# A change to a kernel

A Trainium2 kernel in raw Bass. Each change is traced through the code before it is run; then its result is given, and at the end why.

## The inputs

From the reference program:

~~~python
D_MODEL = 1024
BATCH = 1
SEQ = 1024
DEPTH = 1
DEC_BATCH = 8
DEC_SEQ = 1
PAST_LEN = 8192
PAGE_SIZE = 128
CONV_WIDTH = 3
CONV_A_WIDTH = D_MODEL // 2
SSM_WIDTH = D_MODEL // 2
SSM_GROUP = 16
SSM_GROUPS = SSM_WIDTH // SSM_GROUP
SSM_STATE = 64
D_FF = 2816
PLE_DIM = 256
NORM_EPS = 1e-6
DT_MIN = 1e-3
DT_MAX = 1e-1
IN_PROJ_WIDTH = 3 * CONV_A_WIDTH + SSM_WIDTH + 2 * D_MODEL
SPLITS = (CONV_A_WIDTH, 2 * CONV_A_WIDTH, 3 * CONV_A_WIDTH,
          3 * CONV_A_WIDTH + SSM_WIDTH, 3 * CONV_A_WIDTH + SSM_WIDTH + D_MODEL)
kernel_name = "hybrid_shortconv_s5_convffn_step"
~~~

The reference program's inputs, by name, type and shape:

~~~text
x_prompt: float32 [1, 1024, 1024]
x_sample: float32 [8, 1, 1024]
p_prompt: float32 [1, 1, 1024, 256]
p_sample: float32 [1, 8, 1, 256]
state_conv_a: float32 [1, 8, 2, 512]
state_ssm_re: float32 [1, 8, 32, 64]
state_ssm_im: float32 [1, 8, 32, 64]
state_ffn_conv: float32 [1, 8, 2, 2816]
norm_mix: float32 [1, 1024]
w_in: float32 [1, 1024, 4096]
conv_a_w: float32 [1, 3, 512]
conv_a_b: float32 [1, 512]
w_out_a: float32 [1, 512, 1024]
log_dt: float32 [1, 32]
lam_re: float32 [1, 32, 64]
lam_im: float32 [1, 32, 64]
b_re: float32 [1, 32, 64, 16]
b_im: float32 [1, 32, 64, 16]
c_re: float32 [1, 32, 16, 64]
c_im: float32 [1, 32, 16, 64]
d_skip: float32 [1, 512]
w_glu_a: float32 [1, 512, 1024]
w_glu_b: float32 [1, 512, 1024]
w_o: float32 [1, 1024, 1024]
norm_ffn: float32 [1, 1024]
w_up: float32 [1, 1024, 5632]
ffn_conv_w: float32 [1, 3, 2816]
ffn_conv_b: float32 [1, 2816]
w_down: float32 [1, 2816, 1024]
norm_ple: float32 [1, 1024]
w_ple_gate: float32 [1, 1024, 1024]
w_ple: float32 [1, 256, 1024]
norm_final: float32 [1024]
~~~

## The kernel

This version passes the check below. Parts that the changes do not touch are left out, as marked.

~~~python
import math
from contextlib import ExitStack
import concourse.bass as bass
from concourse import mybir
F32 = mybir.dt.float32
F32R = mybir.dt.float32r
I32 = mybir.dt.int32
ALU = mybir.AluOpType
ACT = mybir.ActivationFunctionType
P = 128
D = 1024
SEQ = 1024
# ... lines 13 to 16 left out
DT = D // P
CA = D // 2
CT = CA // P
# ... lines 20 to 25 left out
UCOL = (0, 384, 768, T)
NOUT = 6
G = 32
NJ = G // 2
HG = 16
NS = 64
CH = 8
NC = SEQ // CH
NBLK = NC // CH
UC = NC + NB
UW = NC + 2 * NB
SW = 2 * NB + NC
EPS = 1e-6
def A_POW(k, c):
    return 2 * k + c
COEF = 2 * (CH + 1)
NPOW1 = COEF + 2
def A_CHUNK(i, c):
    return NPOW1 + 2 * (i - 1) + c
def A_BLOCK(r, c):
    return A_CHUNK(CH, c) if r == 0 else A_CHUNK(CH, 1) + 1 + 2 * (r - 1) + c
NPOW = A_BLOCK(3, 1) + 1
K_MIX, K_FFN, K_PLE, K_CAW, K_CAB, K_DSK, K_FW, K_FB = 0, 8, 16, 24, 36, 40, 44, 110
NK1, NK2 = 44, 88
IN_H, IN_B, IN_C, IN_U, IN_GA, IN_GS = 0, 4, 8, 12, 16, 24
N_U, N_P2, G_P2 = 0, 4, 4
N_P3, G_P3 = 16, 16
N_P4, G_P4 = 32, 32
N_P5, G_P5 = 56, 48
NO = 2 * DT
N_P7, G_P7 = N_P5 + NO, G_P5 + NO
HT = T // 2
H0 = 256
ACC0 = 2 * DT - 1
KH = DT // 2
NW = 7
UP_SLOT = (6, 4, 0, 2)
UP_RUN = (0, 2, 0, 1, 3, 2, 3)
X_A11, X_S3, X_A12, X_S2, X_S1, X_A22, X_S4 = range(7)
KD = FT // 2
ND = 7 * KD
NU = 7 * FT
NA = 4
DN_BANK = (4, 6, 0, 2)
DN_FRESH = (0, 1, 5)
A11, A12, A21, A22 = range(4)
UP0 = (0, 2, 6, 4, 1, 3, 5)
X_HI = (X_A11, X_A12, X_S3, X_S2, X_S1, X_A22, X_S4)
X_LO = (X_A11, X_A12, X_S3, X_S2, X_S1, X_A22, X_S4)
D_P2, D_P1, D_P6, D_P7, D_P4, D_P5, D_P3 = range(7)
T_1, T_3, T_4, T_2 = range(4)
DN_A = (A12, A11, A11, None, A22, A21, A12)
DN_C = (A11, A11, A12, A22, A21, A22, A12)
M_VEC = 0
M_CT = 1
M_RS = (3, 4)
M_CB, M_S0 = 5, 7
M_AP = (6, 8)
M_W1 = 9
M_G = M_W1 + 8
def M_IN(q):
    return M_G + 4 + 4 * q
# ... lines 88 to 93 stand in the diff
        n, each = 16 * (g // 2 + 1), 16
    elif g < G_P5:
        n, each = 16 * (G_P4 // 2) + 32 * ((g - G_P4) // 2 + 1), 32
    else:
        n, each = 16 * (G_P4 // 2) + 32 * DT + 16 * ((g - G_P5) // 2 + 1), 16
    return n if i is None else n + i * (each * per_trip // 2)
class _Steps:
    def __init__(self, eng, sem):
        self.eng, self.sem, self.n, self.i, self.per = eng, sem, 0, None, 0
    def link(self, ins):
        ins.then_inc(self.sem, 1)
        self.n += 1
        self.eng.wait_ge(self.sem, self.n if self.i is None else self.i * self.per + self.n)
    def enter(self, i, per):
        self.i, self.per, self.start = i, per, self.n
    def leave(self, trips):
        assert self.n - self.start == self.per, (self.n - self.start, self.per)
        self.n = self.start + trips * self.per
        self.i = None
def decoder_step(nc, a, out):
    ctx = ExitStack()
    with ctx:
        def sem(name):
            return ctx.enter_context(nc.semaphore(name))
        base = (nc.sbuf_base + 31) // 32 * 32
        TB4 = 4 * T
        A0 = base
        B0 = A0 + 16 * TB4
        C0 = B0 + 8 * TB4
        D0 = C0 + 8 * TB4
        E0 = D0 + 8 * TB4
        def at(name, shape, off, dt=F32):
            return nc.alloc_sbuf_tensor_at(name, shape, dt, offset=off)
        XH = at("XH", [P, DT * T], A0, F32R)
        XL = at("XL", [P, DT * T], A0 + 8 * TB4, F32R)
        XLo = A0 + 8 * TB4
        VA1 = at("VEC1", [NK1, P], XLo + 4 * (7 * T + UCOL[2]))
        VA2 = at("VEC2", [NK2, P], XLo + 4 * (7 * T + UCOL[2]) + 512)
        CN = at("CN", [P, 2, 4, 2, NS], E0 + TB4 + 24576 + TB4)
        CBN = at("CBN", [2 * NB, CA + FF], B0 + 16384)
        S0N = at("S0N", [NB, 2, NJ * P], B0)
        def unit(n):
            return A0 + int(n * TB4)
        OUTT = [at(f"OUTT{i}", [P, D], unit(16) + 4096 * i) for i in range(NOUT)]
        SQA = at("SQA", [P, T], unit(30))
        PB = [at(f"PB{m}", [P, T], unit(31 if m in (0, 7) else 15 + m)) for m in range(DT)]
        GFC = at("GFC", [P, DT], E0 + 4 * TB4 + 26144)
        RT = at("RT", [P, 2, 12], E0 + 4 * TB4 + 26176)
        XN = at("XN", [P, DT, D], B0)
        W1T = at("W1T", [P, 2, NJ, CH * HG], B0)
        MT = at("MT", [P, NJ * (CH + 1) * HG], B0 + 16384)
        BB = at("BB", [P, 2, NJ, HG], B0 + 16384 + 9216)
        VA = at("VA", [P, 2 * CT * T], B0, F32R)
        TL = at("TL", [P, DT * T], B0, F32R)
        SST = at("SST", [NB + 1, 2 * NJ * P], unit(8))
        OST = at("OST", [NB + 2, CA + FF], unit(8) + 16384)
        YH = at("YH", [P, DT * T], unit(0), F32R)
        YL = at("YL", [P, DT * T], unit(22), F32R)
        PH = at("PH", [P, PT * T], unit(0), F32R)
        PL = at("PL", [P, PT * T], unit(2), F32R)
        PHW = at("PHW", [P, 2 * D], unit(4), F32R)
# ... lines 155 to 191 left out
        S = at("S", [P, NJ, 2, SW], D0)
# ... lines 193 to 253 left out
        s_md = sem("s_md")
# ... lines 255 to 287 left out
        s_ul = [sem(f"s_ul{q}") for q in range(CT)]
# ... lines 289 to 293 left out
        s_sc = [sem(f"s_sc{q}") for q in range(CT)]
# ... lines 295 to 368 left out
        def xbank(t, half):
            return PS[:, ((6, 7), (2, 5))[t % 2][half], :]
# ... lines 371 to 464 left out
        def _(sp):
# ... lines 466 to 506 left out
            sp.dma_start(S0N[:, 0, :], a["state_ssm_re"][0].rearrange("b g p -> b (g p)")).then_inc(s_s0n, 16)
            sp.dma_start(S0N[:, 1, :], a["state_ssm_im"][0].rearrange("b g p -> b (g p)")).then_inc(s_s0n, 16)
            for r in range(2):
                sp.wait_ge(s_xe[r], DT + 1)
            sp.dma_start(xscr.rearrange("m p t -> p m t"), XT[:, :].rearrange("p (m t) -> p m t", t=T)).then_inc(s_xsp, 16)
            def conv_group(g):
                q, part = divmod(g - G_P2, 3)
                sp.wait_ge(s_wl, g - 1)
                load(g % 2, tiles_of(win, (IN_H, IN_C, IN_B)[part] + q))
            def load_u(q, U):
                src = uscr[q * P:(q + 1) * P, :].rearrange("(g h) t -> h g t", h=HG)
                for r in range(CH):
                    i = CH - 1 - r
                    sp.dma_start(U[r * HG:(r + 1) * HG, :, NB:NB + NC], src[:, :, i * NC:(i + 1) * NC]).then_inc(s_ul[q], 16)
                sp.dma_start(U[0:HG, :, 0:NB], src[:, :, SEQ:T]).then_inc(s_ul[q], 16)
                sp.dma_start(U[P - HG:P, :, NB + NC:UW], src[:, :, SEQ:T]).then_inc(s_ul[q], 16)
            def states_turn(q):
                sp.wait_ge(s_scan, q + 1)
                sp.dma_start(sscr[q], S[:, 4 * q:4 * q + 4, :, 0:UC]).then_inc(s_sst, 16)
                sp.wait_ge(s_sst, 16 * (q + 1))
                for c in range(2):
                    for two in range(2):
                        rows = SC[q][c * NS:(c + 1) * NS, :, :].rearrange("n (j two) u -> n two j u", two=2)[:, two]
                        sp.dma_start(rows, sscr[q, two * NS:(two + 1) * NS, :, c, :]).then_inc(s_sc[q], 16)
            conv_group(G_P2)
            conv_group(G_P2 + 1)
            sp.wait_ge(s_uz, 1)
            for q in (0, 1):
                sp.wait_ge(s_us[q], 32)
                load_u(q, UU[q])
            conv_group(G_P2 + 2)
            conv_group(G_P2 + 3)
            sp.wait_ge(s_uz, 2)
            sp.wait_ge(s_us[2], 32)
            load_u(2, UU[2])
            conv_group(G_P2 + 4)
            sp.wait_ge(s_us[3], 32)
            load_u(3, UU[3])
            conv_group(G_P2 + 5)
            conv_group(G_P2 + 6)
            sp.wait_ge(s_w2, 1)
            sp.dma_start(w2scr, W2[:, :, :, HG:HG + P]).then_inc(s_w2s, 16)
            conv_group(G_P2 + 7)
            sp.wait_ge(s_mf, M_G + 4)
            sp.wait_ge(s_z, 1)
            for r in range(CH):
                i = CH - 1 - r
                for two in range(2):
                    rows = TO[r * HG:(r + 1) * HG, :, :].rearrange("h (j two) n -> h two j n", two=2)[:, two]
                    sp.dma_start(rows[:, :, i * HG:P], GB[two * HG:(two + 1) * HG, :, 0:P - i * HG]).then_inc(s_to, 16)
            conv_group(G_P2 + 8)
            conv_group(G_P2 + 9)
            sp.wait_ge(s_w2s, 16)
            for c in range(2):
                for two in range(2):
                    rows = WC[c * NS:(c + 1) * NS, :, :].rearrange("n (j two) m -> n two j m", two=2)[:, two]
                    sp.dma_start(rows, w2scr[two * NS:(two + 1) * NS, c, :, :]).then_inc(s_wc, 16)
            conv_group(G_P2 + 10)
            conv_group(G_P2 + 11)
            def gate_load(m, i, j):
                sp.wait_ge(s_wl, i * 4 + (G_P3 + 2 * j - 1))
                load(0, tiles_of(win, m + IN_GA))
# ... lines 569 to 582 stand in the diff
            def y_loads(i):
                for r in range(2):
                    sp.wait_ge(s_y0[r], 32)
                if not isinstance(i, int):
                    for q in range(1, CT):
                        sp.wait_ge(s_ys[q], 64)
                sp.wait_ge(s_yl2, i + 1)
                for g in range(8):
                    sp.dma_start(TA[g * HG:(g + 1) * HG, 0:SEQ].rearrange("h (i c) -> h i c", c=NC),
                                 yscr[i * 8 + g].rearrange("(i h) c -> h i c", h=HG)[:, :, 0:NC]).then_inc(s_yl, 16)
                    sp.dma_start(TA[g * HG:(g + 1) * HG, SEQ:T], yscr[i * 8 + g, 0:HG, NC:UC]).then_inc(s_yl, 16)
                sp.dma_start(TBf[:, :], uscr[bass.ts(i, P), :]).then_inc(s_yl, 16)
            y_loads(0)
            with sp.Fori(1, 4) as i:
                for j in range(2):
                    gate_load(i * 2 + j, i, j)
                    out_load(i * 2 + j, i, j)
                y_loads(i)
            with sp.Fori(0, DT) as m:
                sp.wait_ge(s_wl, m * 2 + (G_P4 - 1))
                load(0, tiles_of(win, m + IN_GS))
                sp.wait_ge(s_wl, m * 2 + G_P4)
                load(1, tiles_of(wgb, m), CT)
                load(1, tiles_of(wga, m), CT, CT)
            def x2_store(n):
                h, m = divmod(n, DT)
                sp.dma_start(x2scr[m, :, h * HT:(h + 1) * HT], x_half(XT, m, h)).then_inc(s_x2[h], 16)
            def wo_load(n):
                sp.wait_ge(s_wl, G_P5 + n - 1)
                load(n % 2, tiles_of(wo, n % DT))
            def xr_load(n):
                h, m = divmod(n, DT)
                sp.dma_start(xr(n), xscr[m, :, h * HT:(h + 1) * HT]).then_inc(s_xr[n % 2], 16)
            def up_load(f):
                if f >= 2:
                    sp.wait_ge(s_wlu, 7 * (f - 1))
                for ab in range(2):
                    sp.dma_start(WU[:, f % 2, ab] if f else WU0[:, ab], tiles_of(wup, f + ab * FT)).then_inc(s_wu[f % 2], 16)
            def p_store(m):
                sp.wait_ge(s_pe, m + 1)
                src = PSTG if m % 2 == 0 else (TA if m == 1 else TC)
                sp.dma_start(pscr[m], src[:, :]).then_inc(s_pp[2 if m == 1 else m % 2], 16)
            def g_store(f):
                sp.wait_ge(s_g, f + 1)
                sp.dma_start(gscr[f], TC[:, :]).then_inc(s_gs, 16)
            def t_load(k):
                b = k % 2
                if k < 2:
                    sp.wait_ge(s_xcd, 7 * KH)
                else:
                    sp.wait_ge(s_tst, 16 * (k - 1))
                for kh in range(2):
                    sp.dma_start(TP[b][:, 2 * kh:2 * kh + 2, :].rearrange("p a n -> p (a n)"), wdn[:, k + kh * KD, :]).then_inc(s_td[b], 16)
            def t_store(k):
                sp.wait_ge(s_tp, 4 * (k + 1))
                sp.dma_start(tscr[k], TP[k % 2][:, :, :]).then_inc(s_tst, 16)
            wo_load(0)
            sp.wait_ge(s_po, N_P5 - 2)
            xr_load(0)
            xr_load(1)
            wo_load(1)
            sp.dma_start(PST[:, :, :], a["p_prompt"][0, 0].rearrange("(t p) d -> p t d", p=P)).then_inc(s_p, 16)
            sp.dma_start(PSS[:, :], a["p_sample"][0, :, 0, :]).then_inc(s_p, 16)
            sp.dma_start(DST[:, :, :], wpl).then_inc(s_p, 16)
# ... lines 647 to 751 left out
            for c, part in enumerate(("re", "im")):
                half = SST[:, c * NJ * P:(c + 1) * NJ * P]
                sp.dma_start(out[f"ssm_{part}_p"][0].rearrange("b g p -> b (g p)"), half[0:1, :]).then_inc(s_so, 16)
                sp.dma_start(out[f"ssm_{part}_s"][0].rearrange("b g p -> b (g p)"), half[1:1 + NB, :]).then_inc(s_so, 16)
# ... lines 756 to 767 left out
        def _(pool):
# ... lines 769 to 803 left out
            pool.wait_ge(s_md, M_IN(CT))
# ... lines 805 to 839 left out
        def _(act):
            own = _Steps(act, s_ac)
            copy = lambda o, i, f=ACT.Copy, **k: nc.scalar.activation(o, i, f, **k)
            def hi(g, slot, n_first, tiles=DT, i=None, per_trip=0):
                act.wait_ge(s_stage[slot], _stage_count(g, i, per_trip))
                if n_first is not None:
                    act.wait_ge(s_po, n_first)
                copy(WH[:, slot * D:slot * D + tiles * P], WST[:, slot, 0:tiles * P]).then_inc(s_wh, 1)
            def evict_misc(k, o, i, **kw):
                act.wait_ge(s_md, k + 1)
# ... lines 850 to 866 left out
            def squares(first, end):
                for t in range(first, end):
# ... lines 869 to 880 left out
            hi(0, 0, None)
            x_evict(2)
            evict_misc(M_VEC, KV[:, :], PS[:, 4, 0:NK1 + NK2])
            act.wait_ge(s_mf, M_VEC + 1)
            split_x(0)
            hi(1, 1, None)
            squares(0, 2)
            for t in range(3, 6):
                x_evict(t)
            split_x(1)
            squares(2, 6)
            for t in range(6, 9):
                x_evict(t)
            split_x(2)
            squares(6, 9)
            act.wait_ge(s_xq, DT + 1)
            copy(SSQ[:, 1, 0:DT + 1], SSQ[:, 0, 0:DT + 1], ACT.Sqrt, bias=EP[:, :], scale=1.0 / D).then_inc(s_xs, 1)
            hi(2, 0, N_U + 1)
            hi(3, 1, N_U + 2)
            act.wait_ge(s_ang, 1)
            copy(CS[:, :, :], KF[:, :, :], ACT.Sin).then_inc(s_sin, 1)
            store_u(0)
            store_u(1)
            def powers(k):
                r0, r1 = ((0, NPOW1), (NPOW1, NPOW))[k]
                evict_misc(M_AP[k], APT[:, r0:r1, :], bank(M_AP[k])[:, 0:(r1 - r0) * NJ].rearrange("p (r j) -> p r j", j=NJ))
            def conv_hi(q, part):
                g = 3 * q + part
                hi(G_P2 + g + 2, g % 2, N_P2 + g + 1)
            def raw_h(q):
                act.wait_ge(s_po, N_P2 + 3 * q + 1)
                if q:
                    act.wait_ge(s_ev, N_P2 + 3 * q)
                else:
                    act.wait_ge(s_us[3], 32)
                copy(v3(TBf[:, :]), set3(N_P2 + 3 * q)).then_inc(s_ev, 1)
            def tap(q):
                act.wait_ge(s_ci, q + 1)
                if q:
                    act.wait_ge(s_vl, q)
                else:
                    act.wait_ge(s_us[2], 32)
                copy(TA[:, :], TBf[:, :], ACT.Identity, scale=KV[:, K_CAW + 2 * CT + q:K_CAW + 2 * CT + q + 1],
                     bias=KV[:, K_CAB + q:K_CAB + q + 1]).then_inc(s_cb, 1)
            hi(4, 0, N_U + 3)
            evict_misc(M_CB, CB[:, :, :], bank(M_CB)[:, 0:(CT + FT) * 16].rearrange("p (t n) -> p t n", n=16))
            store_u(2)
            hi(5, 1, N_P2)
            act.wait_ge(s_xl1, NCH * DT)
            act.wait_ge(s_xsp, 16)
            powers(0)
            store_u(3)
            conv_hi(0, 0)
            evict_misc(M_S0, S0[:, :, :, :], bank(M_S0)[:, 0:256].rearrange("p (c j b) -> p c j b", c=2, b=NB))
            raw_h(0)
            powers(1)
            conv_hi(0, 1)
            tap(0)
            W1f = W1[:, :, :, :].rearrange("p c j n -> p (c j) n")
            for k in range(8):
                evict_misc(M_W1 + k, W1f[:, 4 * k:4 * k + 4, :], bank(M_W1 + k)[:, :].rearrange("p (j n) -> p j n", n=P))
            def evict_states(q):
# ... lines 943 to 951 stand in the diff
                            act.wait_ge(landed, 16)
                    else:
                        yt, landed = SC[q - 1][:, 2 * s:2 * s + 2], s_ys[q]
                    evict_misc(k, yt[:, :, :], bank(k)[:, 0:2 * UC].rearrange("p (g c) -> p g c", c=UC))
                    act.wait_ge(s_mf, k + 1)
                    act.dma_start(yscr[8 * q + 2 * s:8 * q + 2 * s + 2].rearrange("g p c -> p g c"), yt[:, :, :]).then_inc(landed, 16)
            def va_hi(q):
                act.wait_ge(s_ev, N_P2 + 3 * q + 3)
                if q == 0:
                    act.wait_ge(s_bbp, 1)
                if q == 2:
                    act.wait_ge(s_to, 32 * CH)
                copy(tile(VA, VA_HI[q]), TA[:, :]).then_inc(s_vh, 1)
            conv_hi(0, 2)
            conv_hi(1, 0)
            raw_h(1)
            conv_hi(1, 1)
            va_hi(0)
            for k in range(4):
                evict_misc(M_G + k, GB[:, 4 * k:4 * k + 4, :],
                           bank(M_G + k)[0:2 * HG, :].rearrange("p (j n) -> p j n", n=P))
            act.wait_ge(s_w2s, 16)
            for q in range(CT):
                evict_states(q)
            tap(1)
            conv_hi(1, 2)
            va_hi(1)
            conv_hi(2, 0)
            raw_h(2)
            conv_hi(2, 1)
            tap(2)
            conv_hi(2, 2)
            va_hi(2)
            conv_hi(3, 0)
            raw_h(3)
            conv_hi(3, 1)
            tap(3)
            hi(G_P3 + 1, 1, N_P3, CT)
            va_hi(3)
            def tiles_p3(i):
                for j in range(2):
# ... lines 993 to 1002 stand in the diff
                    if first:
                        evict_y(2)
                    if j == 0 or not isinstance(i, int) or i == 0:
                        hi(g + 3, 1, i * 4 + (n + 2), CT, i, 4)
                    if first:
                        evict_y(3)
                act.wait_ge(s_y, i + 1)
                copy(TC[:, 0:SEQ].rearrange("p (b k i) -> p i k b", k=CH, i=CH),
                     TA[:, 0:SEQ].rearrange("p (i k b) -> p i k b", i=CH, k=CH),
                     ACT.Gelu_apprx_tanh).then_inc(s_yg, 1)
                copy(TC[:, SEQ:T], TA[:, SEQ:T], ACT.Gelu_apprx_tanh).then_inc(s_yg, 1)
                act.wait_ge(s_yg, i * 3 + 2)
                if isinstance(i, int) and i == 0:
                    act.wait_ge(s_ys[1], 64)
                copy(tile(YGH, i), TC[:, :]).then_inc(s_yg, 1)
            tiles_p3(0)
            with act.Fori(1, 3) as i:
                tiles_p3(i)
            tiles_p3(3)
            with act.Fori(0, 4) as i:
                for j in range(2):
                    n, g = N_P4 + 3 * j, G_P4 + 2 * j
                    hi(g + 1, 1, i * 6 + n, DT, i, 4)
                    hi(g + 2, 0, i * 6 + (n + 1), DT, i, 4)
                    act.wait_ge(s_ev, i * 6 + (n + 1))
                    copy(TA[:, :], TA[:, :], ACT.Sigmoid).then_inc(s_sg, 1)
                    act.wait_ge(s_po, i * 6 + (n + 2))
                    act.wait_ge(s_tf, i * 2 + (j + 1))
                    copy(v3(TBf[:, :]), set3(n + 1), ACT.Sigmoid).then_inc(s_ev, 1)
                    act.wait_ge(s_tf, i * 2 + (j + 2))
                    copy(tile(TH, i * 2 + j), TA[:, :]).then_inc(s_th, 1)
            def p_hi(k):
                act.wait_ge(s_md, M_PT + k + 1)
                if k < 4:
                    kk, h = divmod(k, 2)
                    copy(PH[:, kk * T + 512 * h:kk * T + 512 * (h + 1)], bank(M_PT + k)[:, :]).then_inc(s_ph, 1)
                else:
                    copy(PH[:, :].rearrange("p (k t) -> p k t", t=T)[:, :, SEQ:T],
                         bank(M_PT + k)[:, 0:2 * NB].rearrange("p (k t) -> p k t", t=NB)).then_inc(s_ph, 1)
            def x_hi(i, k):
                copy(xc(i, 0, k), x_raw(i, k)).then_inc(s_xch, 1)
            def up_hi(f, idx):
                if f == 0:
                    act.wait_ge(s_md, M_PT + 5)
                    act.wait_ge(s_pwl, 2)
                else:
                    act.wait_ge(s_up, 7 * (f - 1) + idx + 1)
                if idx in (0, 2, 6):
                    act.wait_ge(s_wu[f % 2], 32 * (f // 2 + 1))
                else:
                    act.wait_ge(s_ts, 4 * f + ({1: 1, 3: 3, 4: 2, 5: 4} if f else {4: 1, 1: 2, 3: 3, 5: 4})[idx])
                copy(WR[:, idx, 0, :], up_raw(f, idx)).then_inc(s_whu, 1)
            def token_sqrt(h):
                w = 10 * h
                o = SSQ[:, 0, 5 * h:5 * h + 4]
                act.wait_ge(s_nm, h + 1)
                copy(o, PS[:, 6, w:w + 4], ACT.Sqrt, bias=EP[:, :], scale=1.0 / D)
                copy(SSQ[0:4, 0, 5 * h + 4:5 * h + 5], PS[0:4, 6, w + 4:w + 5], ACT.Sqrt, bias=EP[0:4, :], scale=1.0 / D).then_inc(s_rt, 1)
            hi(G_P5 + 1, 1, N_P5)
            for n in range(NO):
                h, m = divmod(n, DT)
                if n + 2 < NO:
                    hi(G_P5 + n + 2, n % 2, N_P5 + n + 1)
# ... lines 1066 to 1219 left out
            hi(G_P7, 0, None)
            hi(G_P7 + 1, 1, None)
# ... lines 1222 to 1238 left out
            hi(G_P7 + 2, 0, N_P7 + 1)
# ... lines 1240 to 1275 left out
            for m in range(1, DT - 1):
                if m + 2 < DT:
                    hi(G_P7 + m + 2, m % 2, N_P7 + m + 1)
# ... lines 1279 to 1302 left out
        def _(dve):
# ... lines 1304 to 1333 left out
            def ct_evict(c):
                dve.wait_ge(s_md, M_CT + c + 1)
# ... lines 1336 to 1344 left out
            def rs_evict(b):
                dve.wait_ge(s_md, M_RS[b] + 1)
# ... lines 1347 to 1365 left out
            half = "j (two p) -> j two p"
            two = lambda v: v.rearrange(half, two=2)
# ... lines 1368 to 1475 left out
            def scan_steps(first, end):
                for i in range(first, end):
                    cmac2(blk[:, :, :, i, :], blk[:, :, :, i - 1, :], A_POW(CH, 0), NBLK)
            def scan_levels(first, end):
                for lv in range(first, end):
# ... lines 1481 to 1483 left out
            def scan_samples():
                n = NJ * NB
                t1, t2, t3, t4 = (x.rearrange("p (a b) -> p a b", a=NJ)
                                  for x in (ST1[:, 0:n], ST1[:, n:2 * n], ST2[:, 0:n], ST2[:, n:2 * n]))
                s0 = [S0[:, c, :, :] for c in range(2)]
                dst = [S[:, :, c, NB:2 * NB] for c in range(2)]
                pw = [APT[:, A_POW(1, c), :].unsqueeze(2).to_broadcast([P, NJ, NB]) for c in range(2)]
                tt(t1, s0[0], pw[0], ALU.mult)
                tt(t2, s0[1], pw[1], ALU.mult)
                tt(t3, s0[1], pw[0], ALU.mult)
                link(tt(t4, s0[0], pw[1], ALU.mult))
                tt(dst[0], dst[0], t1, ALU.add)
                link(tt(dst[1], dst[1], t3, ALU.add))
                tt(dst[0], dst[0], t2, ALU.subtract)
                link(tt(dst[1], dst[1], t4, ALU.add))
                for c in range(2):
                    nc.vector.tensor_copy(FS[:, c, :, 0:1], S[:, :, c, SW - 1:SW])
                    last = nc.vector.tensor_copy(FS[:, c, :, 1:NB + 1], dst[c])
                link(last)
# ... lines 1503 to 1507 left out
                pw = [APT[:, A_CHUNK(1, 0):A_CHUNK(CH, 0), js].rearrange("p (i c) j -> p c j i", c=2)[:, c]
                      .unsqueeze(3).to_broadcast(shp) for c in range(2)]
                dst = [blk[:, c, js, 0:CH - 1, 1:] for c in range(2)]
                src = [blk[:, c, js, CH - 1, 0:NBLK - 1].unsqueeze(2).to_broadcast(shp) for c in range(2)]
                ends = S[:, js, :, SW - NBLK:SW]
                tt(t1, src[0], pw[0], ALU.mult)
                link(tt(t2, src[1], pw[1], ALU.mult))
                link(tt(dst[0], dst[0], t1, ALU.add))
                link(tt(dst[0], dst[0], t2, ALU.subtract))
                tt(t1, src[1], pw[0], ALU.mult)
                link(tt(t2, src[0], pw[1], ALU.mult))
                link(tt(dst[1], dst[1], t1, ALU.add))
                tt(dst[1], dst[1], t2, ALU.add)
                link(nc.vector.tensor_copy(S[:, js, :, 1:NBLK], ends[:, :, :, 0:NBLK - 1]))
                nc.vector.tensor_copy(ends[:, :, :, 0:NB], S0[:, :, js, :].rearrange("p c j b -> p j c b")).then_inc(s_scan, 1)
                dve.wait_ge(s_scan, q + 1)
            def conv(o, x, t, kw, tiles, col):
                def w(k):
                    c = col + kw + k * tiles
                    return KV[:, c:c + 1] if isinstance(c, int) else KV[:, bass.ds(c, 1)]
                st = CB[:, t, :] if isinstance(t, int) else CB[:, bass.ds(t, 1), :].rearrange("p t n -> p (t n)")
                st = st.rearrange("p (b k) -> p k b", k=2)
                stt(o[:, SEQ:T], st[:, 1], w(1), o[:, SEQ:T], ALU.mult, ALU.add)
                link(stt(o[:, 1:SEQ], x[:, 0:SEQ - 1], w(1), o[:, 1:SEQ], ALU.mult, ALU.add))
                stt(o[:, SEQ:T], st[:, 0], w(0), o[:, SEQ:T], ALU.mult, ALU.add)
                return stt(o[:, 2:SEQ], x[:, 0:SEQ - 2], w(0), o[:, 2:SEQ], ALU.mult, ALU.add)
            def conv_c(q):
                n = N_P2 + 3 * q + 1
                dve.wait_ge(s_po, n + 1)
                dve.wait_ge(s_ev, n)
                tt(v3(TBf[:, :]), set3(n), v3(TBf[:, :]), ALU.mult).then_inc(s_ev, 1)
                dve.wait_ge(s_ev, n + 1)
                tt(TBf[:, :], TBf[:, :], TC[:, :], ALU.mult).then_inc(s_ci, 1)
                dve.wait_ge(s_ci, q + 1)
                nc.vector.tensor_copy(LAST[:, q, :], TBf[:, SEQ - 2:T])
            def conv_b(q):
                n = N_P2 + 3 * q + 2
                dve.wait_ge(s_cb, q + 1)
                link(conv(TA, TBf, q, q, CT, K_CAW))
                dve.wait_ge(s_po, n + 1)
                tt(v3(TA[:, :]), set3(n), v3(TA[:, :]), ALU.mult).then_inc(s_ev, 1)
            def va_lo(q):
                dve.wait_ge(s_vh, q + 1)
                tt(tile(VA, VA_HI[q] + 1), TA[:, :], tile(VA, VA_HI[q]).bitcast(F32), ALU.subtract).then_inc(s_vl, 1)
            link(tt(TC[:, :], RS[:, :], RS[:, :], ALU.mult))
            dve.wait_ge(s_md, M_S0 + 1)
            power_rows(nc.vector, link, W1T, BB, range(NJ), CH, MT, 1, (lambda: None, lambda: None)).then_inc(s_w1t, 1)
            conv_c(0)
            power_rows(nc.vector, link, W2, CTT, range(NJ), CH + 1, MT, -1, (lambda: None, lambda: conv_b(0))).then_inc(s_w2, 1)
            dve.wait_ge(s_md, M_G)
            link(nc.vector.memset(BBP[:, :, :, :], 0.0))
            for two in range(2):
                rows = slice(two * NS, two * NS + NS)
                last = nc.vector.tensor_copy(BBP[rows, :, :, two * HG:(two + 1) * HG], BB[rows, :, :, :])
            last.then_inc(s_bbp, 1)
            va_lo(0)
            conv_c(1)
            dve.wait_ge(s_mf, M_IN(CT))
            nc.vector.memset(S[:, :, :, 0:1], 0.0)
            scan_steps(1, 4)
            conv_b(1)
            va_lo(1)
# ... lines 1570 to 1578 stand in the diff
            scan_spread(2)
            scan_spread(3)
            conv_b(3)
            va_lo(3)
            dve.wait_ge(s_vl, CT)
            nc.vector.tensor_copy(SSC[:, 0:1], EP[:, :]).then_inc(s_yl2, 1)
            with dve.Fori(0, 4) as i:
                own.enter(i, 2)
                for j in range(2):
                    n = N_P3 + 2 * j
                    tf = tile(TF, i * 2 + j)
                    dve.wait_ge(s_md, M_YO((2, CT)[j]))
                    scaled(n, tf, i * 4 + n)
                    if j == 1:
                        dve.wait_ge(s_yl, i * 272 + 272)
                        tt_y = stt(TA[:, :], TBf[:, :], KV[:, bass.ds(i + K_DSK, 1)], TA[:, :], ALU.mult, ALU.add)
                        tt_y.then_inc(s_y, 1)
                    dve.wait_ge(s_sa, i * 2 + (j + 1))
                    link(tt(tf, tf, RS[:, :], ALU.mult))
                    dve.wait_ge(s_po, i * 4 + (n + 2))
                    tt(v3(tf), set3(n + 1), v3(tf), ALU.mult).then_inc(s_ev, 1)
                dve.wait_ge(s_yg, i * 3 + 3)
                tt(tile(YGL, i), TC[:, :], tile(YGH, i).bitcast(F32), ALU.subtract).then_inc(s_yl2, 1)
                own.leave(4)
            dve.wait_ge(s_yl2, CT + 1)
            nc.vector.tensor_copy(SSC[:, 0:1], EP[:, :]).then_inc(s_tf, 1)
            nc.vector.tensor_copy(SSC[:, 1:2], EP[:, :]).then_inc(s_tl, 1)
            with dve.Fori(0, 4) as i:
                own.enter(i, 2)
                for j in range(2):
                    n = N_P4 + 3 * j
                    m = i * 2 + j
                    dve.wait_ge(s_tl, i * 2 + (j + 1))
                    scaled(n, TA[:, :], i * 6 + n)
                    dve.wait_ge(s_ev, i * 6 + (n + 2))
                    dve.wait_ge(s_po, i * 6 + (n + 3))
                    tt(v3(TBf[:, :]), set3(n + 2), v3(TBf[:, :]), ALU.mult).then_inc(s_ev, 1)
                    dve.wait_ge(s_ev, i * 6 + (n + 3))
                    dve.wait_ge(s_sg, i * 2 + (j + 1))
                    link(tt(TA[:, :], TA[:, :], TBf[:, :], ALU.mult))
                    tt(TA[:, :], TA[:, :], tile(TF, m), ALU.add).then_inc(s_tf, 1)
                    dve.wait_ge(s_th, i * 2 + (j + 1))
                    tt(tile(TL, m), TA[:, :], tile(TH, m).bitcast(F32), ALU.subtract).then_inc(s_tl, 1)
                own.leave(4)
            def p_lo(k):
                dve.wait_ge(s_ph, k + 1)
                if k < 4:
                    kk, h = divmod(k, 2)
                    w = slice(kk * T + 512 * h, kk * T + 512 * (h + 1))
                    tt(PL[:, w], bank(M_PT + k)[:, :], PH[:, w].bitcast(F32), ALU.subtract).then_inc(s_mf, 1)
                else:
                    w3 = lambda t: t.rearrange("p (k t) -> p k t", t=T)[:, :, SEQ:T]
                    tt(w3(PL[:, :]), bank(M_PT + k)[:, 0:2 * NB].rearrange("p (k t) -> p k t", t=NB),
                       w3(PH[:, :].bitcast(F32)), ALU.subtract).then_inc(s_mf, 1)
            def roots_half(h):
                c = 5 * h
                dve.wait_ge(s_rt, h + 1)
                nc.vector.reciprocal(SSQ[0:4, 1, c + 4:c + 5], SSQ[0:4, 0, c + 4:c + 5])
                nc.vector.reciprocal(SSQ[:, 1, c:c + 4], SSQ[:, 0, c:c + 4]).then_inc(s_r7, 1)
            def roots_spread(h):
                dve.wait_ge(s_t7, h + 1)
                nc.vector.tensor_copy(RS[:, h * HT:h * HT + 512], PS[:, 7, :])
# ... lines 1641 to 1945 left out
        def _(pe):
# ... lines 1947 to 1963 left out
            def misc(k):
                if k >= 2:
                    pe.wait_ge(s_mf, k - 1)
                return bank(k)
# ... lines 1968 to 1996 left out
            def x_turn(t):
# ... lines 1998 to 2000 left out
                for half in range(2):
                    if t >= 2:
                        pe.wait_ge(s_xe[half], t - 1)
                    for m in range(4):
                        f = slice((4 * half + m) * P, (4 * half + m + 1) * P)
                        src = XN[:, t, f] if t < DT else XS[:, f]
                        last = tr(xbank(t, half)[:, m * P:m * P + w], src, IDN[0:w, 0:w])
                    last.then_inc(s_xt, 1)
            def u_chunk(n, c, first):
# ... lines 2010 to 2012 left out
                for k in range(DT):
                    if first:
# ... lines 2015 to 2035 left out
            def rs_turns():
                pe.wait_ge(s_rs, 1)
                for b in range(2):
                    dst = misc(M_RS[b])
# ... lines 2040 to 2043 left out
                    last.then_inc(s_md, 1)
# ... lines 2045 to 2050 left out
            tr(b[:, NK1:NK1 + NK2], VA2[:, :], IDN[0:NK2, 0:NK2]).then_inc(s_md, 1)
# ... lines 2052 to 2061 left out
            for c in range(2):
                b = misc(M_CT + c)
                for e in range(4):
                    last = tr(b[:, e * P:(e + 1) * P], CN[:, c, e, :, :].rearrange("p two n -> p (two n)"), IDN[:, :])
                last.then_inc(s_md, 1)
            u_chunk(1, 1, False)
            u_chunk(0, 2, True)
            rs_turns()
            u_chunk(1, 2, False)
            def cb_turns(k):
                if k == 0:
                    return
                if k == 1:
                    pe.wait_ge(s_cbn, 32)
                b = misc(M_CB)
                for t in range(4 * (k - 1), min(4 * k, CT + FT)):
                    last = tr(b[:, 16 * t:16 * (t + 1)], CBN[:, t * P:(t + 1) * P], IDN[0:16, 0:16])
                if k == DT - 1:
                    last.then_inc(s_md, 1)
            def s0_turns(k):
                if k == 0:
                    pe.wait_ge(s_s0n, 32)
                b = misc(M_S0)
                for r in range(4 * k, 4 * k + 4):
                    c, j = divmod(r, NJ)
                    last = tr(b[:, r * NB:(r + 1) * NB], S0N[:, c, j * P:(j + 1) * P], IDN[0:NB, 0:NB])
                if k == DT - 1:
                    last.then_inc(s_md, 1)
            u_product(2, cb_turns)
            u_product(3)
            def powers(s):
                r0, r1 = ((0, NPOW1), (NPOW1, NPOW))[s]
                pe.wait_ge(s_pow, s + 1)
                b = misc(M_AP[s])
                for r in range(r0, r1):
                    last = tr(b[:, (r - r0) * NJ:(r - r0 + 1) * NJ], AP[:, r, :], IDN[0:NJ, 0:NJ])
                last.then_inc(s_md, 1)
            powers(0)
            group(G_P2)
            product(N_P2, N_P2, 0, DT, XH, XL, s0_turns)
            group(G_P2 + 1)
            product(N_P2 + 1, N_P2 + 1, D, DT, XH, XL)
            powers(1)
            group(G_P2 + 2)
            product(N_P2 + 2, N_P2 + 2, 0, DT, XH, XL)
            pe.wait_ge(s_w1t, 1)
            for k in range(8):
                b = misc(M_W1 + k)
                for j in range(4):
                    c, jj = divmod(4 * k + j, NJ)
                    last = tr(b[:, j * P:(j + 1) * P], W1T[:, c, jj, :], IDN[:, :])
                last.then_inc(s_md, 1)
            def responses():
                pe.wait_ge(s_w2, 1)
                pe.wait_ge(s_bbp, 1)
                for s in range(4):
                    b = misc(M_G + s)
                    for idx in range(4):
                        for c in range(2):
                            last = mm(b[0:2 * HG, idx * P:(idx + 1) * P], BBP[:, c, 4 * s + idx, :],
                                      W2[:, c, 4 * s + idx, 0:P], start=(c == 0), stop=(c == 1))
                    last.then_inc(s_md, 1)
            def inputs_to_states(q):
                pe.wait_ge(s_ul[q], 160)
                for j in range(4):
                    b = misc(M_IN(q) + j)
                    for two in range(2):
                        for c in range(2):
                            last = mm(b[two * NS:(two + 1) * NS, c * UC:(c + 1) * UC],
# ... lines 2131 to 2144 stand in the diff
                        mm(o, WC[:, 8 * q + gl, :], SC[q][:, gl, :], start=True, stop=False)
                        last = mm(o, TO[:, 8 * q + gl, :], UU[q % 2][:, gl, NB:UW], start=False, stop=True)
                    last.then_inc(s_md, 1)
            def conv_product(q, part):
                g, n = G_P2 + 3 * q + part, N_P2 + 3 * q + part
                group(g)
                product(n, n, (g % 2) * D, DT, XH, XL)
            conv_product(1, 0)
            conv_product(1, 1)
            responses()
            for q in range(CT):
                inputs_to_states(q)
            conv_product(1, 2)
            for part in range(3):
                conv_product(2, part)
            for part in range(3):
                conv_product(3, part)
            def out_a(n, wait_n, g):
                group(g)
                pe.wait_ge(s_ev, wait_n - 1)
                for k in range(CT):
                    pe.wait_ge(s_vl, k + 1)
                    w = slice(D + k * P, D + (k + 1) * P)
                    for r, (ww, lo) in enumerate(((WH, 0), (WH, 1), (WL, 0))):
                        x = tile(VA, VA_HI[k] + lo)
                        for c in range(NCH):
                            last = mm(PS[:, 3 * (n % 2) + c, 0:TN], ww[:, w], x[:, c * TN:(c + 1) * TN],
                                      start=(k == 0 and r == 0), stop=(k == CT - 1 and r == 2))
                last.then_inc(s_po, 1)
            def gate(n, wait_n, g):
                group(g)
                product(n, wait_n, 0, DT, XH, XL)
            gate(N_P3, N_P3, G_P3)
            outputs(0)
            outputs(1)
            out_a(N_P3 + 1, N_P3 + 1, G_P3 + 1)
            outputs(2)
            outputs(3)
            gate(N_P3 + 2, N_P3 + 2, G_P3 + 2)
            out_a(N_P3 + 3, N_P3 + 3, G_P3 + 3)
            gate(N_P3 + 4, N_P3 + 4, G_P3 + 4)
            with pe.Fori(1, 4) as i:
                for j in range(2):
                    n, g = N_P3 + 2 * j, G_P3 + 2 * j
                    out_a(n + 1, i * 4 + (n + 1), i * 4 + (g + 1))
                    gate(n + 2, i * 4 + (n + 2), i * 4 + (g + 2))
            def glu(n, wait_n, g):
                group(g)
                product(n + 1, wait_n + 1, D, CT, YGH, YGL, lambda k: pe.wait_ge(s_yl2, k + 2))
                product(n + 2, wait_n + 2, D + CT * P, CT, YGH, YGL)
            with pe.Fori(0, 3) as i:
                for j in range(2):
                    n, g = N_P4 + 3 * j, G_P4 + 2 * j
                    glu(n, i * 6 + n, i * 4 + (g + 1))
                    gate(n + 3, i * 6 + (n + 3), i * 4 + (g + 2))
            n, g = N_P4 + 18, G_P4 + 12
            glu(n, n, g + 1)
            gate(n + 3, n + 3, g + 2)
            glu(n + 3, n + 3, g + 3)
            def transpose_p(k):
                b = misc(M_PT + k)
                if k < 4:
# ... lines 2207 to 2212 left out
                last.then_inc(s_md, 1)
# ... lines 2214 to 2260 left out
            def up_product(f, idx):
# ... lines 2262 to 2282 left out
                first = idx in (0, 1, 3, 4)
                last = None
                for k in range(KH):
# ... lines 2286 to 2288 left out
                    for r, (lo, xl) in enumerate(((0, 0), (0, 1), (1, 0))):
                        for c in range(2):
                            last = mm(pair_cols(b, c), WR[:, idx, lo, w], xc(idx, xl, k)[:, HCOLS[c]],
                                      start=(first and k == 0 and r == 0), stop=(k == KH - 1 and r == 2),
                                      skip_group_check=not first)
# ... lines 2294 to 2354 left out
            def states_out(k):
                b = misc(M_OUT + k)
# ... lines 2357 to 2363 left out
                last.then_inc(s_md, 1)
# ... lines 2365 to 2449 left out
~~~

## The check

Each version is built for the chip and then run in the instruction-level simulator with its race detector on. The run must end, and the outputs must be finite and agree with the reference within bounds. A version can fail by a data race, a semaphore race, a deadlock, NaN or inf, wrong values, a read of memory that it has not written, or a refusal by the build. The simulator fills memory that was never written with NaN and refuses most reads of bytes that still belong to an earlier tile.

## Change 1, to the kernel above

~~~diff
--- before.py
+++ after.py
@@ -88,6 +88,7 @@
 def M_YO(q):
     return M_IN(CT) + 4 * q
 M_PT = M_YO(CT)
+YO = ((0, 0), (0, 1), (1, 0), (1, 1), (0, 2), (0, 3), (1, 2), (1, 3), *((q, s) for q in (2, 3) for s in range(4)))
 M_OUT = M_PT + 5
 def _stage_count(g, i=None, per_trip=0):
     if g % 2 == 0 or g < G_P4:
@@ -569,14 +570,14 @@
             def out_load(m, i, j):
                 sp.wait_ge(s_wl, i * 4 + (G_P3 + 2 * j))
                 load(1, tiles_of(woa, m), CT)
+            gate_load(0, 0, 0)
+            out_load(0, 0, 0)
             states_turn(0)
-            gate_load(0, 0, 0)
+            gate_load(1, 0, 1)
             states_turn(1)
-            out_load(0, 0, 0)
             states_turn(2)
-            gate_load(1, 0, 1)
+            out_load(1, 0, 1)
             states_turn(3)
-            out_load(1, 0, 1)
             for q in (2, 3):
                 sp.wait_ge(s_md, M_YO(q - 2) + 4)
                 load_u(q, UU[q - 2])
@@ -943,9 +944,10 @@
                 for j in range(4):
                     k = M_IN(q) + j
                     evict_misc(k, S[:, 4 * q + j, :, NB:SW], bank(k)[:, 0:2 * UC].rearrange("p (c n) -> p c n", n=UC))
-            def evict_y(q):
-                for s in range(4):
-                    k = M_YO(q) + s
+            def evict_y(half):
+                for r in range(4 * half, 4 * half + 4):
+                    q, s = YO[r]
+                    k = M_YO(0) + r
                     if q == 0:
                         yt, landed = YST[s % 2], s_y0[s % 2]
                         if s >= 2:
@@ -993,10 +995,9 @@
                     n, g = N_P3 + 2 * j, G_P3 + 2 * j
                     m = i * 2 + j
                     first = isinstance(i, int) and i == 0 and j == 0
+                    hi(g + 2, 0, i * 4 + (n + 1), DT, i, 4)
                     if first:
                         evict_y(0)
-                    hi(g + 2, 0, i * 4 + (n + 1), DT, i, 4)
-                    if first:
                         evict_y(1)
                     act.wait_ge(s_ev, i * 4 + (n + 1))
                     copy(tile(TF, m), tile(TF, m), ACT.Sigmoid).then_inc(s_sa, 1)
@@ -1570,9 +1571,9 @@
             scan_steps(4, CH)
             conv_c(2)
             scan_levels(0, 4)
-            scan_samples()
             conv_b(2)
             va_lo(2)
+            scan_samples()
             scan_spread(0)
             scan_spread(1)
             conv_c(3)
@@ -2131,14 +2132,15 @@
                                       W1[:, c, 4 * q + j, two * NS:(two + 1) * NS], UU[q][:, 2 * j + two, 0:UC],
                                       start=True, stop=True)
                     last.then_inc(s_md, 1)
-            def outputs(q):
-                if q == 0:
+            def outputs(half):
+                if half == 0:
                     pe.wait_ge(s_to, 32 * CH)
                     pe.wait_ge(s_wc, 64)
-                pe.wait_ge(s_ul[q], 160 * (1 + q // 2))
-                pe.wait_ge(s_sc[q], 64)
-                for s in range(4):
-                    b = misc(M_YO(q) + s)
+                for r in range(4 * half, 4 * half + 4):
+                    q, s = YO[r]
+                    pe.wait_ge(s_ul[q], 160 * (1 + q // 2))
+                    pe.wait_ge(s_sc[q], 64)
+                    b = misc(M_YO(0) + r)
                     for idx in range(2):
                         gl = 2 * s + idx
                         o = b[:, idx * UC:(idx + 1) * UC]
~~~

### Trace

**Step 1. The hunks in order.**
- `YO`: a new host table of sixteen (q, s) pairs that gives a block order for the output blocks.
- SP stream: `gate_load(0,0,0)` and `out_load(0,0,0)` move ahead of `states_turn(0)`; `gate_load(1,0,1)` and `out_load(1,0,1)` change places among the turns. Touches the staging slots, `s_wl`, `sscr`, `SC`, `s_sc`. The `load_u(q, UU[q - 2])` loop is context.
- ACT `evict_y(half)`: takes (q, s) from `YO`, with k = `M_YO(0) + r`. Touches `YST`, `SC[q-1]`, `s_y0`, `s_ys`, `yscr`.
- ACT `tiles_p3`: `hi(g + 2, 0, ...)` moves ahead of `evict_y(0)`. Touches `WH` slot 0.
- DVE: `scan_samples()` moves after `conv_b(2)` and `va_lo(2)`. Touches `S`, `FS`, `ST1`, `ST2`.
- PE `outputs(half)`: same order from `YO`, with waits `s_ul[q]` and `s_sc[q]` per block. Touches `UU[q % 2]`, `SC[q]`, the misc banks and `s_md`.

**Step 2. Numbers.** `M_W1` = 9, so `M_G` = 17, `M_IN(0)` = 21, and `M_IN(CT)` = `M_YO(0)` = 37. Misc turn k raises `s_md` to k+1. Block r has k = 37 + r. From `YO`: r0 (0,0), r1 (0,1), r2 (1,0), r3 (1,1), r4 (0,2), r5 (0,3), r6 (1,2), r7 (1,3), r8 to r11 are q = 2, r12 to r15 are q = 3. All sixteen pairs occur once, and PE and ACT use the same table, so bank and eviction numbering agree.

**Step 3. Can the early SP loads hang?** `gate_load(0,0,0)` waits for `s_wl` ≥ 15 and `out_load(0,0,0)` for `s_wl` ≥ 16. On the printed ACT order, group 15 is `conv_hi(3, 0)`, which follows `va_hi(2)`. That waits for `s_ev` from `conv_b(2)`, now ahead of `scan_samples()` on DVE, and for `s_to`, whose DMAs SP issued earlier. Nothing printed in this chain needs `s_sc` or `s_sst`. The producer of `s_wl` is left out. `gate_load(1,0,1)` needs `s_wl` ≥ 17, the split of group `G_P3 + 1`'s predecessor in slot 0, group 16; its load is already issued. No cycle is visible.

**Step 4. Does `hi(g + 2)` ahead of `evict_y(0)` hang ACT?** It waits for the stage of group 18, loaded after `states_turn(0)`, and for `s_po` ≥ 17, which `gate(N_P3, ...)` raises on PE before `outputs(0)`. Since that gate product is complete, slot 0 of `WH` is free. PE then stands in block r2 at most, waiting for `s_mf`, which ACT reaches next. This holds.

**Step 5. Does q = 1's eviction overwrite states that q = 0 still reads?** For q = 1, `yt` is `SC[q - 1][:, 2 * s:2 * s + 2]`. Block r2 (1,0) writes `SC[0]` groups 0 and 1, and r3 (1,1) groups 2 and 3. Those were read by r0 and r1 through `SC[q][:, gl, :]` with `gl = 2 * s + idx`. Blocks r4 and r5, still to come, read groups 4 to 7. These go to r6 and r7, whose evictions wait for `s_md` 44 and 45, above r5's 43. The Trainium skill's TensorE page says matmuls complete in program order, so those reads are past. For q = 2 the target is `SC[1]`, whose last reader r7 precedes r8. The interleave is consistent here.

**Step 6. `YST`.** r4 is (0,2), using `YST[0]`, and waits `landed` ≥ 16 on `s_y0[0]`, the store from r0. r5 does the same with `YST[1]`. Both semaphores end at 32, which is what `y_loads` requires. `s_ys[1]` still reaches 64 by r7. `yscr` rows follow `8 * q + 2 * s`, so no row moves.

**Step 7. `UU`, the other buffer that is recycled.** PE reads `UU[q % 2][:, gl, NB:UW]`. With q = 0, `UU[0]` is read in r0, r1, r4 and r5; with q = 1, `UU[1]` in r2, r3, r6 and r7. SP reloads it:

`for q in (2, 3): sp.wait_ge(s_md, M_YO(q - 2) + 4)` then `load_u(q, UU[q - 2])`.

For q = 2 the wait is `s_md` ≥ 41. In the old block order that meant all four q = 0 blocks were done. Now 41 is the count after r3, k = 40. Blocks r4 (k = 41) and r5 (k = 42) have yet to read `UU[0]` groups 4 to 7.

What does the load write? `U[r * HG:(r + 1) * HG, :, NB:NB + NC]` for eight r, all groups, plus the sample columns. It overlaps exactly the bytes r4 and r5 read as the moving operand.

For q = 3 the wait is `M_YO(1) + 4` = 45, the count after r7, the last reader of `UU[1]`. That one is right.

**Step 8. Does something else hold SP back until r5?** Before the loop SP passes `states_turn(2)`, `out_load(1,0,1)` and `states_turn(3)`. The turns wait for `s_scan` 3 and 4, raised by DVE in `scan_spread`, ahead of `conv_b(3)` and `va_lo(3)`. `out_load(1,0,1)` waits for `s_wl` ≥ 18, the split of group 17, whose `hi` sits before `va_hi(3)` on ACT, ahead of every eviction. None depends on r4 or r5. `s_wl`'s own waits are not printed, but its index needs no output block.

From PE's side: r4 waits `s_ul[0]` ≥ 160, already met by the first load, and `misc` waits `s_mf` ≥ 40, the eviction of r2. Neither waits for the reload, which counts on `s_ul[2]`. So the DMA writes and the r4 and r5 reads are unordered in both directions. The same holds if the DMA happens to be late: no edge joins them. If it is early, q = 0's last outputs would use q = 2's inputs.

**Step 9. The remaining places.** `dve.wait_ge(s_md, M_YO((2, CT)[j]))` with j = 0 waits for 45, after r7; that is unaffected, since PE issues r0 to r7 before `out_a`. `outputs(2)` asks for `s_ul[2]` ≥ 320, supplied by the reload. On DVE, `scan_samples()` writes `S[:, :, c, NB:2 * NB]` and still precedes `scan_spread(0)`, which overwrites or signals from those rows; `conv_b(2)` works on `TA` and `TBf`. The link counter runs in issue order, so its numbers shift consistently. The internals of `scan_levels` and the first lines of `scan_spread` are left out.

**Step 10. Weighing.** One fault stands: the reload of `UU[0]` is released by `s_md` ≥ 41, while r4 and r5 read it at counts 42 and 43. The missing ordering exists on every schedule and the race detector should report it; wrong values would be the consequence only on some timings and later. No deadlock or build refusal is visible. The forecast is a data race between the SP's DMA into `UU[0]` and PE's matmuls.

Verdict before the run: it fails with a data race (chance of passing: 4 in 100).

### Result

The version failed with a data race.

~~~text
RaceCondition: Single-core race (core 0)
WRITE(U0_130) without proper synchronization with prior op READ(U0_130) which is PE instruction #1561, but this WRITE is only synchronized with PE instructions through #1559. The current op is SDMA packets on HWDGE queue of SP (qSPDynamicHW) engines 0,1,2,3,4,5,6,7,8,9,10,11,12,13,14,15 (#123 on engine 0).
Prior Instruction I-7935 :  PE Matmult out=[dt.float32@PS_set+3584:[[4096, 128], [1, 136]]] in=[dt.float32@U0_130_set+584:[[1152, 128], [1, 136]], dt.float32@TO_119_set+512:[[4096, 128], [1, 128]]] start_tensor_calc=False stop_tensor_calc=True tile_size=(128, 128) tile_position=(0, 0) 
Current Instruction I-338 :  SP DMACopy wait:S[s_md]>=41 out=[dt.float32@U0_130_set+8:[[1152, 16], [144, 8], [1, 128]]] in=[dt.float32@uscr_set+265088:[[1032, 16], [16512, 8], [1, 128]]] queue=qSPDynamicHW mode=Copy oob_is_err=True cce_op=AluOpType.bypass single_packet=False ant_dge_precooked=True  update:S[s_ul2]+=16
~~~

## Trying a fix

Step 7 found this. The WRITE is `load_u(2, UU[0])`, released by `s_md>=41`. The READ, PE #1561 at `U0_130_set+584`, is 4 * 144 + 8: group 4, block r4. The reload needs 43, r5's count; for q = 3, 45 stays.

~~~diff
--- before.py
+++ after.py
@@ -580,5 +580,5 @@
             states_turn(3)
             for q in (2, 3):
-                sp.wait_ge(s_md, M_YO(q - 2) + 4)
+                sp.wait_ge(s_md, M_YO(0) + 2 * q + 2)
                 load_u(q, UU[q - 2])
             def y_loads(i):
~~~

The wait becomes 43 for q = 2 and 45 for q = 3, so each reload follows the last reader of its buffer. No cycle arises: r4 and r5 need the first load of `UU[0]` and evictions on ACT, not the reload. The run stopped here, so a fault in the later blocks or in left-out lines could still show. The recounted reuse of `SC` and `YST` argues against one. Chance of passing: 90 in 100.

The patched version passed the check.

The run confirms that 43 and 45 order each reload after its buffer's last reader, and that no later fault or deadlock shows; the patched version was not run on a chip. The patch cures the fault. It keeps every hunk and gives up only the reload of `UU[0]` beside blocks r4 and r5, which no single correct wait ahead of `load_u` allows. The moves of `scan_samples()` and of the SP loads passed together with it, so none is proven alone.

## Why change 1 failed

Where one wait alone frees a buffer, it must count at least up to the last block, in the order issued, that reads it. The rule comes from the code: SP learns here only through `s_md` that PE has read `UU[0]`. Before the change, the four q = 0 blocks were the first four output turns, so `M_YO(q - 2) + 4` covered them. A chip has the hazard too: the Trainium skill's architecture page says that engines synchronise only through semaphores and that unsynchronised access is a real hazard.

The trace in hindsight. Step 7 decided it, by setting the unchanged wait against the new block order; step 8 closed off the other paths that could have held SP back. Only the word "exactly" in step 7 is too strong: the load also writes columns `0:NB`, which r4 and r5 do not read, and leaves columns `NB + NC:UW` of the first 112 partitions, which they do read, alone. The overlap on the other columns is real. The first result settles the race on `UU[0]`. The pass of the patched version settles, for the simulator, the doubts about deadlock in steps 3 and 4, about the `SC` and `YST` reuse in steps 5 and 6, and about the moved `scan_samples()` in step 9. Steps 3 and 8 rested in part on the left-out producer of `s_wl`, and step 9 on the left-out `scan_levels` and the first lines of `scan_spread`. The wrong values that step 10 expects on some timings were not seen in any run.

To carry over. When blocks are reordered under a shared running counter, recompute every wait on that counter that releases a buffer, including those in unchanged lines of another engine, against the new position of the buffer's last reader.
